# A change to a kernel

A Trainium2 kernel in Tile. Each change is traced through the code before it is run; then its result is given, and at the end why.

## The inputs

From the reference program:

~~~python
D_MODEL = 1024
BATCH = 1
SEQ = 512
DEPTH = 2
N_A_LAYERS = DEPTH // 2
N_B_LAYERS = DEPTH - N_A_LAYERS
EPS = 1e-6
PLE_DIM = 256
D_FF = ((8 * D_MODEL // 3 + 255) // 256) * 256
A_KEY_DIM = 128
A_HEADS = D_MODEL // A_KEY_DIM
A_VAL_DIM = D_MODEL // A_HEADS
A_WIDTH = A_HEADS * A_KEY_DIM
A_CHUNK = 64
B_HEADS = 16
B_NOPE = 128
B_ROPE = 64
B_VDIM = 128
B_Q_LORA = 512
B_KV_LORA = 256
Q_BLOCK = 128
ROPE_THETA = 10000.0
kernel_name = 'yoco_hgrn2_mla_macaron_ple'
_drawn_inputs = setup_inputs
def setup_inputs(seed: int = 0) -> dict:
    key = jax.random.key(seed)
    ks = jax.random.split(key, 24)
    f32 = jnp.float32
    def w(k, shape, fan_in):
        return jax.random.normal(k, shape, f32) * (fan_in ** -0.5)
    def gain(k, shape):
        return 1.0 + 0.02 * jax.random.normal(k, shape, f32)
    offset = jax.random.randint(ks[2], (BATCH, 1), 0, 1024, dtype=jnp.int32)
    positions = offset + jnp.arange(SEQ, dtype=jnp.int32)[None, :]
    return {
        'x': jax.random.normal(ks[0], (BATCH, SEQ, D_MODEL), f32),
        'p': jax.random.normal(ks[1], (DEPTH, BATCH, SEQ, PLE_DIM), f32),
        'positions': positions,
        'norm_gains': gain(ks[3], (DEPTH, 4, D_MODEL)),
        'ffn_w_in': w(ks[4], (DEPTH, 2, D_MODEL, 2 * D_FF), D_MODEL),
        'ffn_w_out': w(ks[5], (DEPTH, 2, D_FF, D_MODEL), D_FF),
        'ple_w_gate': w(ks[6], (DEPTH, D_MODEL, D_MODEL), D_MODEL),
        'ple_w_in': w(ks[7], (DEPTH, PLE_DIM, D_MODEL), PLE_DIM),
        'a_w_in': w(ks[8], (N_A_LAYERS, D_MODEL, 4 * A_WIDTH), D_MODEL),
        'a_lb_logits': 0.1 * jax.random.normal(ks[9], (N_A_LAYERS + 1, A_WIDTH), f32),
        'a_out_gain': gain(ks[10], (N_A_LAYERS, A_VAL_DIM)),
        'a_w_out': w(ks[11], (N_A_LAYERS, A_WIDTH, D_MODEL), A_WIDTH),
        'kv_norm_in': gain(ks[12], (D_MODEL,)),
        'kv_w_down': w(ks[13], (D_MODEL, B_KV_LORA + B_ROPE), D_MODEL),
        'kv_latent_norm': gain(ks[14], (B_KV_LORA,)),
        'kv_w_up': w(ks[15], (B_KV_LORA, B_HEADS * (B_NOPE + B_VDIM)), B_KV_LORA),
        'b_w_dq': w(ks[16], (N_B_LAYERS, D_MODEL, B_Q_LORA), D_MODEL),
        'b_q_norm': gain(ks[17], (N_B_LAYERS, B_Q_LORA)),
        'b_w_uq': w(ks[18], (N_B_LAYERS, B_Q_LORA, B_HEADS * (B_NOPE + B_ROPE)), B_Q_LORA),
        'b_w_out': w(ks[19], (N_B_LAYERS, B_HEADS * B_VDIM, D_MODEL), B_HEADS * B_VDIM),
        'final_norm': gain(ks[20], (D_MODEL,)),
    }
def setup_inputs(seed=0):
    import zlib
    import numpy as np
    out = dict(_drawn_inputs(seed))
    spreads = {}
    factors = {'a_out_gain': 5.632,
     'kv_norm_in': 8.0,
     'kv_latent_norm': 8.0,
     'b_q_norm': 8.0,
     'final_norm': 2.949}
    for name, (base, spread) in spreads.items():
        noise = np.random.default_rng([zlib.crc32(name.encode()), seed]).standard_normal(out[name].shape)
        drawn = base * np.exp(spread * noise) if base else spread * noise
        out[name] = __import__('jax').numpy.asarray(drawn.astype(out[name].dtype))
    for name, factor in factors.items():
        out[name] = (out[name] * factor).astype(out[name].dtype)
    return out
~~~

## The kernel

This version passes the check below. Parts that the changes do not touch are left out, as marked.

~~~python
from contextlib import ExitStack
import numpy as np
import concourse.bass as bass
import concourse.tile as tile
from concourse import mybir
from concourse._compat import with_exitstack
F32 = mybir.dt.float32
F32R = mybir.dt.float32r
I32 = mybir.dt.int32
AF = mybir.ActivationFunctionType
ALU = mybir.AluOpType
AX = mybir.AxisListType
P = 128
T = 512
NT = T // P
D = 1024
KC = D // P
DFF = 2816
NF = DFF // P
NH = NF // 2
A_HEADS = 8
B_HEADS = 16
EPS = 1e-6
WB = 8
STEPS = [1, 4, 16]
MASKED = -(2.0 ** 100)
MAGIC = 12582912.0
TWO_PI_1 = 6.28125
TWO_PI_2 = float(np.float32(2.0 * np.pi - 6.28125).view(np.uint32).__and__(np.uint32(0xFFFFF000)).view(np.float32))
TWO_PI_3 = float(np.float32(2.0 * np.pi - 6.28125 - TWO_PI_2))
PI_LOW = float(np.nextafter(np.float32(np.pi), np.float32(0)))
V_GAIN = 0
V_KVIN = 64
V_FIN = 72
V_LAT = 80
V_QN = 82
V_AOUT = 86
V_LB = 87
V_N = 103
C_ID = 0
C_J = 128
C_MASK = 256
C_FREQ = 768
C_SIGN = 769
C_N = 770
@with_exitstack
def kernel_body(
    ctx: ExitStack,
    tc: tile.TileContext,
    xT: bass.AP,
    pT: bass.AP,
    pos: bass.AP,
    wall: bass.AP,
    vec: bass.AP,
    cst: bass.AP,
    msk: bass.AP,
    outT: bass.AP,
):
    nc = tc.nc
    act, dve, pool, pe = nc.scalar, nc.vector, nc.gpsimd, nc.tensor
    cpool = ctx.enter_context(tc.tile_pool(name="cpool", bufs=1))
    wpool = ctx.enter_context(tc.tile_pool(name="wpool", bufs=1))
    spool = ctx.enter_context(tc.tile_pool(name="spool", bufs=1))
    tpool = ctx.enter_context(tc.tile_pool(name="tpool", bufs=1))
    qpool = ctx.enter_context(tc.tile_pool(name="qpool", bufs=1))
    psum = ctx.enter_context(tc.tile_pool(name="psum", bufs=1, space=bass.MemoryType.PSUM))
    count = [0]
    def name(s):
        count[0] += 1
        return f"{s}{count[0]}"
    def slot(s="s", dt=F32, tag="s"):
        return spool.tile([P, T], dt, tag=tag, bufs=BUFS[tag], name=name(s))
    def tiny(n=4):
        return tpool.tile([P, n], F32, tag="t", bufs=40, name=name("t"))
    def mm_bank():
        return psum.tile([P, T], F32, tag="mm", bufs=4, name=name("mm"))
    def aux_bank():
        return psum.tile([P, T], F32, tag="aux", bufs=4, name=name("aux"))
    BUFS = {"s": 38, "v": 9, "r": 14, "o": 8, "p": 6, "b": 4}
    FETCH_OFF = 200
    EV_OFF = 400
    vc = cpool.tile([P, V_N], F32, name="vc")
    cs = cpool.tile([P, C_N], F32, name="cs")
    ident = cs[:, C_ID : C_ID + P]
    mhalf = cpool.tile([P, NT], F32, name="mhalf")
    dve.memset(mhalf, -0.5)
    ones = cpool.tile([P, 1], F32, name="ones")
    dve.memset(ones, 1.0)
    jmat = cs[:, C_J : C_J + P]
    stream = {"n": 0, "tiles": 0, "ready": [], "now": None}
    def soon(n):
        return tc.high_priority(offset=n)
    def fetch(pieces=1):
        i = stream["tiles"]
        stream["tiles"] += 1
        raw = wpool.tile([P, WB * P], F32, tag="raw", bufs=3, name=name("raw"))
        nc.sync.dma_start(raw, wall[i])
        hi = wpool.tile([P, WB * P], F32R, tag="whi", bufs=3, name=name("whi"))
        lo = wpool.tile([P, WB * P], F32R, tag="wlo", bufs=3, name=name("wlo"))
        n = WB * P // pieces
        for p in range(pieces):
            s = slice(p * n, (p + 1) * n)
            act.copy(hi[:, s], raw[:, s])
            dve.tensor_tensor(out=lo[:, s], in0=raw[:, s], in1=hi[:, s].bitcast(F32), op=ALU.subtract)
        stream["ready"].append((hi, lo))
    def block(n=1):
        j = stream["n"] % WB
        if j == 0:
            if not stream["ready"]:
                with soon(FETCH_OFF if stream["tiles"] > 8 else 0):
                    fetch()
            stream["now"] = stream["ready"].pop(0)
        assert j + n <= WB
        stream["n"] += n
        s = slice(j * P, (j + n) * P)
        return tuple(w[:, s] for w in stream["now"])
    def mm3(out, a, b, first, last):
        pe.matmul(out, a[0], b[0], start=first, stop=False)
        pe.matmul(out, a[0], b[1], start=False, stop=False)
        pe.matmul(out, a[1], b[0], start=False, stop=last)
    def chain(rhs):
        ps = mm_bank()
        n = len(rhs)
        for k in range(n):
            mm3(ps, block(), rhs[k], k == 0, k == n - 1)
        return ps
    def split(src, scale=None, tag="s"):
        hi, lo = slot("hi", F32R, tag), slot("lo", F32R, tag)
        if scale is None:
            act.copy(hi, src)
            dve.tensor_tensor(out=lo, in0=src, in1=hi.bitcast(F32), op=ALU.subtract)
        else:
            act.activation(hi, src, AF.Copy, scale=scale)
            dve.scalar_tensor_tensor(
                out=lo, in0=src, scalar=scale, in1=hi.bitcast(F32), op0=ALU.mult, op1=ALU.subtract
            )
        return hi, lo
    class Stats:
        def __init__(self, n):
            self.n, self.acc, self.seen = n, None, 0
        def add(self, src):
            self.seen += 1
            sq = slot("sq", F32, "r")
            act.activation(sq, src, AF.Square)
            if self.acc is None:
                self.acc = sq
            else:
                eng = dve if self.seen == self.n else pool
                eng.tensor_tensor(out=self.acc, in0=self.acc, in1=sq, op=ALU.add)
        def sums(self):
            return column_sums(self.acc)
        def columns(self, sums=None):
            v, r = tiny(), tiny()
            dve.tensor_scalar(
                out=v, in0=self.sums() if sums is None else sums, scalar1=1.0 / (self.n * P), scalar2=EPS, op0=ALU.mult, op1=ALU.add
            )
            pool.tensor_tensor(out=r, in0=v, in1=mhalf, op=ALU.pow)
            return r
    def column_dots(*srcs):
        pt = aux_bank()
        for j in range(NT):
            for i, src in enumerate(srcs):
                pe.matmul(
                    pt[:, j : j + 1], src[:, j * P : (j + 1) * P], ones[:, 0:1],
                    start=i == 0, stop=i == len(srcs) - 1,
                )
        return pt[:, 0:NT]
    def column_sums(src):
        pt = aux_bank()
        for j in range(NT):
            pe.transpose(pt[:, j * P : (j + 1) * P], src[:, j * P : (j + 1) * P], ident)
        r = tiny()
        dve.tensor_reduce(out=r, in_=pt.rearrange("p (j q) -> p j q", j=NT), axis=AX.X, op=ALU.add)
        return r
    def spread(r):
        pb = aux_bank()
        for j in range(NT):
            pe.transpose(pb[:, j * P : (j + 1) * P], r[:, j : j + 1].to_broadcast([P, P]), ident)
        return pb
    def rows(stats, sums=None):
        r = stats.columns(sums)
        pb = spread(r)
        rb = slot("rb", F32, "b")
        act.copy(rb, pb)
        return r, rb
    x = [slot("x") for _ in range(KC)]
    def load(c):
        nc.sync.dma_start(x[c], xT[c * P : (c + 1) * P, :])
    def gain(col, c):
        return vc[:, col + c : col + c + 1]
    def ffn(xg, rb, post, beside=None, primed=()):
        primed = list(primed)
        for half in range(2):
            hidden = []
            for f in range(NH):
                pg, pu = (primed.pop(0) if primed else chain(xg) for _ in range(2))
                g = slot("g", F32, "r")
                dve.tensor_tensor(out=g, in0=pg, in1=rb, op=ALU.mult)
                act.activation(g, g, AF.Silu)
                pool.tensor_tensor(out=g, in0=g, in1=rb, op=ALU.mult)
                dve.tensor_tensor(out=g, in0=pu, in1=g, op=ALU.mult)
                hidden.append(split(g, None, "o" if f < 4 else "v" if f < 8 else "s"))
                if half == 1 and f == 5 and beside is not None:
                    beside()
            for m in range(KC):
                po = chain(hidden)
                dve.scalar_tensor_tensor(
                    out=x[m], in0=po, scalar=0.5, in1=x[m], op0=ALU.mult, op1=ALU.add
                )
                if half == 1:
                    post(m)
    class Next:
        def __init__(self, cols, stats=True):
            self.cols = cols
            self.xg = [[] for _ in cols]
            self.stats = Stats(KC)
        def __call__(self, m):
            for i, col in enumerate(self.cols):
                self.xg[i].append(split(x[m], gain(col, m)))
            self.stats.add(x[m])
    def gcol(layer, i):
        return V_GAIN + (layer * 4 + i) * KC
    def bounds():
        lbt = tpool.tile([P, 6 * A_HEADS], F32, tag="lb", bufs=1, name="lbt")
        lg0 = vc[:, V_LB : V_LB + A_HEADS]
        lg1 = vc[:, V_LB + A_HEADS : V_LB + 2 * A_HEADS]
        part = [lbt[:, i * A_HEADS : (i + 1) * A_HEADS] for i in range(6)]
        dve.tensor_tensor(out=part[0], in0=lg0, in1=lg1, op=ALU.max)
        dve.tensor_tensor(out=part[1], in0=lg0, in1=part[0], op=ALU.subtract)
        dve.tensor_tensor(out=part[2], in0=lg1, in1=part[0], op=ALU.subtract)
        act.activation(lbt[:, 3 * A_HEADS : 5 * A_HEADS], lbt[:, A_HEADS : 3 * A_HEADS], AF.Exp)
        dve.tensor_tensor(out=part[5], in0=part[3], in1=part[4], op=ALU.add)
        dve.reciprocal(part[0], part[5])
        dve.tensor_tensor(out=part[1], in0=part[3], in1=part[0], op=ALU.mult)
        dve.tensor_scalar(out=part[2], in0=part[1], scalar1=-1.0, scalar2=1.0, op0=ALU.mult, op1=ALU.add)
        return part[1], part[2]
    def hgrn(xg, stats, lower, upper, post):
        rt, rb = rows(stats)
        mk = slot("mk", I32)
        nc.scalar.dma_start(mk[:, 0 : 96 * len(STEPS)], msk)
        outs = [None] * A_HEADS
        place = [(0, 0), (1, 0), (2, 0), (1, 384)]
        def values(p):
            w = [block(2) for _ in range(KC)]
            tiles = []
            for i in range(2):
                pv = mm_bank()
                with soon(EV_OFF):
                    hi, lo = slot("vhi", F32R, "v"), slot("vlo", F32R, "v")
                for n in range(2):
                    j = 2 * i + n
                    cols = slice(256 * n, 256 * n + 256)
                    for k in range(KC):
                        xs = tuple(a[:, j * P : (j + 1) * P] for a in xg[k])
                        mm3(pv[:, cols], xs, w[k], k == 0, k == KC - 1)
                    with soon(EV_OFF):
                        act.activation(hi[:, cols], pv[:, cols], AF.Copy, scale=rt[:, j : j + 1])
                        dve.scalar_tensor_tensor(
                            out=lo[:, cols], in0=pv[:, cols], scalar=rt[:, j : j + 1], in1=hi[:, cols].bitcast(F32),
                            op0=ALU.mult, op1=ALU.subtract,
                        )
                tiles.append((hi, lo))
            return [
                [
                    tuple(a[:, 256 * (j % 2) + P * e : 256 * (j % 2) + P * e + P] for a in tiles[j // 2])
                    for j in range(NT)
                ]
                for e in range(2)
            ]
        def keys(h):
            pf = chain(xg)
            pq = chain(xg)
            with soon(EV_OFF):
                f, k, q, run = slot("f"), slot("k"), slot("q"), slot("T")
                dve.tensor_tensor(out=f, in0=pf, in1=rb, op=ALU.mult)
                dve.scalar_tensor_tensor(
                    out=q, in0=pq, scalar=float(P) ** -0.5, in1=rb, op0=ALU.mult, op1=ALU.mult
                )
                act.activation(k, f, AF.Sigmoid, scale=-1.0)
                act.activation(f, f, AF.Sigmoid)
                pool.tensor_scalar(
                    out=f, in0=f, scalar1=upper[:, h : h + 1], scalar2=lower[:, h : h + 1], op0=ALU.mult, op1=ALU.add
                )
                pool.tensor_scalar(out=k, in0=k, scalar1=upper[:, h : h + 1], scalar2=1.0, op0=ALU.mult, op1=ALU.mult)
                decay, at = [], 0
                def room(n, c):
                    nonlocal at
                    at += n
                    return run[:, at - n : at].rearrange("p (b c) -> p b c", c=c)
# ... lines 290 to 307 left out
        def recur(res, f, k, q, decay, v):
# ... lines 309 to 317 left out
            qq = qpool.tile([P, 2 * T], F32, tag="qq", bufs=2, name=name("qq"))
# ... lines 319 to 371 left out
            def double(t, m):
                nb = T // (2 * m)
                qd = q.rearrange("p (b h m) -> p b h m", h=2, m=m)
                kd = k.rearrange("p (b h m) -> p b h m", h=2, m=m)
                dve.tensor_tensor(
                    out=qd[:, :, 1, :], in0=qd[:, :, 1, :], in1=t[:, :, 0:1].to_broadcast([P, nb, m]), op=ALU.mult
                )
                pool.tensor_tensor(
                    out=kd[:, :, 0, :], in0=kd[:, :, 0, :], in1=t[:, :, 1:2].to_broadcast([P, nb, m]), op=ALU.mult
                )
# ... lines 382 to 432 left out
        def gate(h):
            pg = chain(xg)
            with soon(EV_OFF):
                g = slot("g", F32, "s")
                dve.tensor_tensor(out=g, in0=pg, in1=rb, op=ALU.mult)
                act.activation(g, g, AF.Sigmoid)
            return g
        def finish(h, o1, sg):
            dve.scalar_tensor_tensor(
                out=o1, in0=o1, scalar=vc[:, V_AOUT : V_AOUT + 1], in1=sg, op0=ALU.mult, op1=ALU.mult
            )
            outs[h] = split(o1, None, "o")
        def project(half):
            for m in range(KC):
                po = chain(outs[4 * half : 4 * half + 4])
                with soon(EV_OFF):
                    dve.tensor_tensor(out=x[m], in0=po, in1=x[m], op=ALU.add)
                    if half == 1:
                        post(m)
# ... lines 452 to 472 left out
        project(1)
    def embed(layer):
        pp = []
        for c in range(2):
            raw = slot("p", F32, "r")
            nc.scalar.dma_start(raw, pT[layer, c * P : (c + 1) * P, :])
            pp.append(split(raw, None, "p"))
        return pp
    def ple(xg, pp, rb, post, n=KC):
        emb = []
        for m in range(KC):
            ps = chain(pp)
            e = slot("e", F32, "o")
            act.copy(e, ps)
            emb.append(e)
        for m in range(n):
            pg = chain(xg)
            g = slot("g", F32, "s")
            dve.tensor_tensor(out=g, in0=pg, in1=rb, op=ALU.mult)
            act.activation(g, g, AF.Sigmoid)
            dve.tensor_tensor(out=g, in0=g, in1=emb[m], op=ALU.mult)
            dve.tensor_tensor(out=x[m], in0=x[m], in1=g, op=ALU.add)
            post(m)
        return emb
    def last(xg, pp, rb):
        scaled, stats, halves = [], Stats(KC - 1), []
        def post(m):
            stats.add(x[m])
            o = slot("xf")
            act.activation(o, x[m], AF.Copy, scale=gain(V_FIN, m))
            scaled.append(o)
        m = KC - 1
        emb = ple(xg, pp, rb, post, m)
        w = [block() for _ in range(KC)]
        half = T // 2
        for h in range(2):
            s = slice(h * half, (h + 1) * half)
            pg = mm_bank()
            for k in range(KC):
                mm3(pg[:, 0:half], w[k], tuple(a[:, s] for a in xg[k]), k == 0, k == KC - 1)
            g = slot("g", F32, "v")[:, 0:half]
            dve.tensor_tensor(out=g, in0=pg[:, 0:half], in1=rb[:, s], op=ALU.mult)
            act.activation(g, g, AF.Sigmoid)
            dve.tensor_tensor(out=g, in0=g, in1=emb[m][:, s], op=ALU.mult)
            dve.tensor_tensor(out=g, in0=x[m][:, s], in1=g, op=ALU.add)
            sq = slot("sq", F32, "r")[:, 0:half]
            act.activation(sq, g, AF.Square)
            sums = aux_bank()
            js = range(h * NT // 2, (h + 1) * NT // 2)
            for j in js:
                c = slice(j * P, (j + 1) * P)
                pe.matmul(sums[:, j : j + 1], stats.acc[:, c], ones, start=True, stop=False)
                pe.matmul(sums[:, j : j + 1], sq[:, c.start - s.start : c.stop - s.start], ones, start=False, stop=True)
            v, q = tiny(2), tiny(2)
            act.activation(v, sums[:, js[0] : js[-1] + 1], AF.Copy, scale=1.0 / D, bias=EPS)
            pool.tensor_tensor(out=q, in0=v, in1=mhalf[:, 0:2], op=ALU.pow)
            r = aux_bank()[:, 0:half]
            for n in range(2):
                pe.transpose(r[:, n * P : (n + 1) * P], q[:, n : n + 1].to_broadcast([P, P]), ident)
            halves.append((s, g, r))
        for s, g, r in halves:
            view = outT[:, s].rearrange("(i c p) t -> i p c t", c=2, p=P)
            for i in range(KC // 2):
                o = slot("o").rearrange("p (c t) -> p c t", c=2)
                for c in range(2):
                    n = 2 * i + c
                    if n == m:
                        dve.scalar_tensor_tensor(
                            out=o[:, c], in0=g, scalar=gain(V_FIN, m), in1=r, op0=ALU.mult, op1=ALU.mult
                        )
                    else:
                        dve.tensor_tensor(out=o[:, c], in0=scaled[n][:, s], in1=r, op=ALU.mult)
                nc.sync.dma_start(view[i], o)
    def rotary():
        pi_ = slot("pos", I32, "r")
        nc.scalar.dma_start(pi_, pos.to_broadcast([P, T]))
        pf = slot("posf", F32, "r")
        dve.tensor_copy(pf, pi_)
        ang = slot("ang", F32, "r")
        dve.tensor_scalar(
            out=ang, in0=pf, scalar1=cs[:, C_FREQ : C_FREQ + 1], scalar2=None, op0=ALU.mult
        )
        def nearest(src, unit):
            t, k = slot("t", F32, "r"), slot("k", F32, "r")
            dve.tensor_scalar(out=t, in0=src, scalar1=1.0 / unit, scalar2=MAGIC, op0=ALU.mult, op1=ALU.add)
            dve.tensor_scalar(out=k, in0=t, scalar1=-MAGIC, scalar2=unit, op0=ALU.add, op1=ALU.mult)
            return k
        kt = slot("kt", F32, "r")
        dve.tensor_scalar(out=kt, in0=ang, scalar1=1.0 / (2.0 * np.pi), scalar2=None, op0=ALU.mult)
        kn = nearest(kt, 1.0)
        kh = nearest(kn, 2048.0)
        kl = slot("kl", F32, "r")
        dve.tensor_tensor(out=kl, in0=kn, in1=kh, op=ALU.subtract)
        r = ang
        for c in (TWO_PI_1, TWO_PI_2, TWO_PI_3):
            for kk in (kh, kl):
                new = slot("r", F32, "r")
                dve.scalar_tensor_tensor(out=new, in0=kk, scalar=-c, in1=r, op0=ALU.mult, op1=ALU.add)
                r = new
        rc = slot("rc", F32, "r")
        dve.tensor_scalar(out=rc, in0=r, scalar1=PI_LOW, scalar2=-PI_LOW, op0=ALU.min, op1=ALU.max)
        ra, rq = slot("ra", F32, "r"), slot("rq", F32, "r")
        dve.scalar_tensor_tensor(out=ra, in0=rc, scalar=-1.0, in1=rc, op0=ALU.mult, op1=ALU.max)
        dve.tensor_scalar(
            out=rq, in0=ra, scalar1=-1.0, scalar2=float(np.float32(np.pi / 2)), op0=ALU.mult, op1=ALU.add
        )
        sin, cos = slot("sin", F32, "p"), slot("cos", F32, "p")
        act.activation(sin, rc, AF.Sin)
        act.activation(cos, rq, AF.Sin)
        return sin, cos
    class Shared:
        def __init__(self):
            self.banks = [aux_bank() for _ in range(3)]
            self.xk = {}
        def take(self, c):
            self.xk[c] = split(x[c], gain(V_KVIN, c))
        def add(self, c):
            xk = self.xk.pop(c)
            for m in range(3):
                mm3(self.banks[m], block(), xk, c == 0, c == KC - 1)
        def finish(self, rb):
            self.st = Stats(2)
            self.lat = []
            for m in range(2):
                c = slot("c")
                dve.tensor_tensor(out=c, in0=self.banks[m], in1=rb, op=ALU.mult)
                self.st.add(c)
                self.lat.append(c)
            self.kr = slot("kr")
            dve.tensor_tensor(out=self.kr, in0=self.banks[2], in1=rb, op=ALU.mult)
    def shared(sh, sin, cos):
        st, lat, kr = sh.st, sh.lat, sh.kr
        tab = slot("tab")
        pool.tensor_scalar(out=tab[0:64, :], in0=cos[0:64, :], scalar1=1.0, scalar2=1.0, op0=ALU.mult, op1=ALU.mult)
        pool.tensor_scalar(
            out=tab[64:128, :], in0=sin[64:128, :], scalar1=cs[64:128, C_SIGN : C_SIGN + 1], scalar2=1.0,
            op0=ALU.mult, op1=ALU.mult,
        )
        kt = slot("kt")
        dve.tensor_tensor(out=kt, in0=kr, in1=tab, op=ALU.mult)
        pj = aux_bank()
        pe.matmul(pj, jmat, kt, start=True, stop=True)
        krope = split(pj)
        _, rc = rows(st)
        cn = []
        for m in range(2):
            c = slot("cn")
            dve.scalar_tensor_tensor(
                out=c, in0=lat[m], scalar=gain(V_LAT, m), in1=rc, op0=ALU.mult, op1=ALU.mult
            )
            cn.append(split(c))
        return cn, krope
    def mla(xg, stats, cn, krope, sin, cos, post):
        _, rb = rows(stats)
        st = Stats(4)
        cq = []
        for m in range(4):
            ps = chain(xg)
            c = slot("cq")
            dve.tensor_tensor(out=c, in0=ps, in1=rb, op=ALU.mult)
            st.add(c)
            cq.append(split(c, gain(V_QN, m)))
        rq = st.columns()
        sc = tiny()
        dve.tensor_scalar(out=sc, in0=rq, scalar1=float(192.0 ** -0.5), scalar2=None, op0=ALU.mult)
        def rope(group):
            pa, pb = chain(cq), chain(cq)
            qa, qb, ta, tb = (slot("rt", F32, "p") for _ in range(4))
            act.copy(qa, pa)
            act.copy(qb, pb)
            dve.tensor_tensor(out=ta, in0=qa, in1=cos, op=ALU.mult)
            pool.tensor_tensor(out=tb, in0=qb, in1=sin, op=ALU.mult)
            dve.tensor_tensor(out=ta, in0=ta, in1=tb, op=ALU.subtract)
            h1, l1 = split(ta, None, "b")
            dve.tensor_tensor(out=qb, in0=qb, in1=cos, op=ALU.mult)
            pool.tensor_tensor(out=qa, in0=qa, in1=sin, op=ALU.mult)
            dve.tensor_tensor(out=qb, in0=qb, in1=qa, op=ALU.add)
            h2, l2 = split(qb, None, "b")
            res = []
            for j in range(4):
                d = slot("qr", F32R)
                s = slice(32 * j, 32 * j + 32)
                for i, src in enumerate((h1, h2, l1, l2)):
                    nc.sync.dma_start(d[32 * i : 32 * i + 32, :].bitcast(F32), src[s, :].bitcast(F32))
                res.append(d)
            return res
        def values(p):
            w = [block(2) for _ in range(2)]
            tiles = []
            for i in range(2):
                pv = mm_bank()
                for n in range(2):
                    j = 2 * i + n
                    for k in range(2):
                        ck = tuple(a[:, j * P : (j + 1) * P] for a in cn[k])
                        mm3(pv[:, 256 * n : 256 * n + 256], ck, w[k], k == 0, k == 1)
                tiles.append(split(pv, None, "v"))
            return [
                [
                    tuple(a[:, 256 * (j % 2) + P * e : 256 * (j % 2) + P * e + P] for a in tiles[j // 2])
                    for j in range(NT)
                ]
                for e in range(2)
            ]
        def scores(qr):
            pk = chain(cn)
            kk = split(pk)
            pq = chain(cq)
            qq = split(pq)
            pt = [slot("P", F32, "r") for _ in range(3)]
            where = [(1, 384), (2, 0), (1, 0), (0, 0)]
            den = tiny()
            res = []
            for i in range(NT):
                w = (i + 1) * P
                qs = slice(i * P, w)
                ps = aux_bank()
                s = ps[:, 0:w]
                mm3(s, (qq[0][:, qs], qq[1][:, qs]), (kk[0][:, 0:w], kk[1][:, 0:w]), True, False)
                pe.matmul(s, qr[:, qs], krope[0][:, 0:w], start=False, stop=False)
                pe.matmul(s, qr[:, qs], krope[1][:, 0:w], start=False, stop=True)
                b, o = where[i]
                p = pt[b][:, o : o + w]
                mx, nb = tiny(1), tiny(1)
                dve.tensor_tensor_reduce(
                    out=p, in0=s, in1=cs[:, C_MASK + T - w : C_MASK + T], scale=1.0, scalar=-3.0e38,
                    op0=ALU.add, op1=ALU.max, accum_out=mx,
                )
                dve.tensor_scalar(
                    out=nb, in0=mx, scalar1=sc[:, i : i + 1], scalar2=-1.0, op0=ALU.mult, op1=ALU.mult
                )
                act.activation(p, p, AF.Exp, bias=nb, scale=sc[:, i : i + 1], accum_out=den[:, i : i + 1])
                rl = tiny(1)
                dve.reciprocal(rl, den[:, i : i + 1])
                pool.tensor_scalar(out=p, in0=p, scalar1=rl, scalar2=1.0, op0=ALU.mult, op1=ALU.mult)
                res.append(p)
            return res
        def weigh(prob, v):
            place = [(0, 0), (1, 0), (2, 0), (1, 384)]
            banks = [aux_bank() for _ in range(3)]
            for i in range(NT):
                for j in range(i + 1):
                    b, o = place[j]
                    o += (i - j) * P
                    pe.transpose(banks[b][:, o : o + P], prob[i][:, j * P : (j + 1) * P], ident)
            at = []
            for b, w in ((0, 512), (1, 512), (2, 256)):
                hi, lo = slot("ph", F32R, "r"), slot("pl", F32R, "r")
                act.copy(hi[:, 0:w], banks[b][:, 0:w])
                dve.tensor_tensor(
                    out=lo[:, 0:w], in0=banks[b][:, 0:w], in1=hi[:, 0:w].bitcast(F32), op=ALU.subtract
# ... lines 724 to 731 left out
        outs = []
        def project(n, part):
            pair = outs[2 * n : 2 * n + 2]
            for m in range(part * KC // 2, (part + 1) * KC // 2):
                po = chain(pair[::-1] if n < B_HEADS // 2 - 1 else pair)
                dve.tensor_tensor(out=x[m], in0=po, in1=x[m], op=ALU.add)
                if n == B_HEADS // 2 - 1:
                    post(m)
        qr, vals = rope(0), values(0)
        last = None
        for h in range(B_HEADS):
            ahead = h < B_HEADS - 1
            rotated, value = qr[h % 4], vals[h % 2]
            if h % 4 == 3 and ahead:
                qr = rope(h // 4 + 1)
            if h % 2 == 1 and ahead:
                vals = values(h // 2 + 1)
            pr = scores(rotated)
            if last is not None:
                outs.append(weigh(*last))
            last = (pr, value)
# ... lines 753 to 755 left out
        outs.append(weigh(*last))
        for part in range(2):
            project(B_HEADS // 2 - 1, part)
    first = Next([gcol(0, 0)])
    primed, heads = [mm_bank() for _ in range(4)], []
    def prime(c, *ks):
        for k in ks:
            w = tuple(a[:, k * P : (k + 1) * P] for a in heads[c])
            mm3(primed[c], w, first.xg[0][k], k == 0, k == KC - 1)
    def head(pieces=1):
        fetch(pieces)
        heads.append(stream["ready"].pop(0))
        stream["n"] += WB
    with tc.manual_schedule(engines={mybir.EngineType.SP, mybir.EngineType.PE}):
        nc.sync.dma_start(vc, vec)
        load(0)
        first(0)
        head(4)
        prime(0, 0)
        for m in range(1, KC):
            load(m)
            first(m)
            if m == 2:
                head(2)
                prime(0, 1, 2)
                prime(1, 0, 1, 2)
            if m == 4:
                head(2)
                for c in range(2):
                    prime(c, 3, 4)
                prime(2, *range(5))
            if m == 5:
                nc.sync.dma_start(cs, cst)
            if m > 4:
                for c in range(3):
                    if m < KC - 1:
                        prime(c, m)
        sums = first.stats.sums()
        for c in range(3):
            prime(c, KC - 1)
        head()
        rb = rows(first.stats, sums)[1]
        prime(3, *range(KC))
    tables, held = [], []
    n1 = Next([gcol(0, 1)])
    def prepare():
        tables.extend(rotary())
        tables.extend(bounds())
    ffn(first.xg[0], rb, n1, prepare, primed)
    sin, cos, lower, upper = tables
    n2 = Next([gcol(0, 2)])
    hgrn(n1.xg[0], n1.stats, lower, upper, n2)
    n3 = Next([gcol(0, 3)])
    ffn(n2.xg[0], rows(n2.stats)[1], n3, lambda: held.append(embed(0)))
    n4 = Next([gcol(1, 0)])
    rb = rows(n3.stats)[1]
    sh = Shared()
    def both(m):
        n4(m)
        sh.take(m)
        if m > 0:
            sh.add(m - 1)
    ple(n3.xg[0], held[0], rb, both)
    sh.add(KC - 1)
    rb = rows(n4.stats)[1]
    sh.finish(rb)
    cn, krope = shared(sh, sin, cos)
    n5 = Next([gcol(1, 1)])
    ffn(n4.xg[0], rb, n5)
    n6 = Next([gcol(1, 2)])
    mla(n5.xg[0], n5.stats, cn, krope, sin, cos, n6)
    n7 = Next([gcol(1, 3)])
    ffn(n6.xg[0], rows(n6.stats)[1], n7, lambda: held.append(embed(1)))
    last(n7.xg[0], held[1], rows(n7.stats)[1])
def _blocks(w):
    k, m = w.shape
    return w.reshape(k // P, P, m // P, P).transpose(2, 0, 1, 3).reshape(-1, P, P)
def _rows(w):
    k, m = w.shape
    return w.reshape(k // P, P, m // P, P).transpose(0, 2, 1, 3).reshape(-1, P, P)
def _stream(i):
    out = []
    def ffn(l, n):
        wi = i["ffn_w_in"][l, n]
        wo = i["ffn_w_out"][l, n]
        for half in range(2):
            for f in range(half * NH, half * NH + NH):
                out.append(_blocks(wi[:, f * P : (f + 1) * P]))
                out.append(_blocks(wi[:, DFF + f * P : DFF + (f + 1) * P]))
            out.append(_blocks(wo[half * NH * P : (half + 1) * NH * P]))
    def ple(l, beside=None):
        out.append(_blocks(i["ple_w_in"][l]))
        for m in range(KC):
            out.append(_blocks(i["ple_w_gate"][l][:, m * P : (m + 1) * P]))
            if beside is not None and m > 0:
                out.append(_blocks(beside[(m - 1) * P : m * P]))
        if beside is not None:
            out.append(_blocks(beside[(KC - 1) * P :]))
    ffn(0, 0)
    wa = i["a_w_in"][0]
    wq, wf, wi, wg = (wa[:, n * D : (n + 1) * D] for n in range(4))
    wo = i["a_w_out"][0]
    def head(w, h, n=1):
        return w[:, h * P : (h + n) * P]
    pairs = A_HEADS // 2
    for p in range(-1, pairs):
        if p < pairs - 1:
            out.append(_rows(head(wi, 2 * p + 2, 2)))
            for h in (2 * p + 2, 2 * p + 3):
                out.append(_blocks(head(wf, h)))
                out.append(_blocks(head(wq, h)))
        if p > 0:
            out.extend(_blocks(head(wg, 2 * p - 2 + e)) for e in range(2))
        if p == pairs - 1:
            out.extend(_blocks(head(wg, 2 * p + e)) for e in range(2))
    out.append(_blocks(wo[: 4 * P]))
    out.append(_blocks(wo[4 * P :]))
    ffn(0, 1)
    wd = i["kv_w_down"]
    x1, x2 = wd[:, 256:288], wd[:, 288:320]
    ple(0, np.concatenate([wd[:, :256], x1, x2, x2, x1], axis=1))
    ffn(1, 0)
    out.append(_blocks(i["b_w_dq"][0]))
    wq = i["b_w_uq"][0].reshape(512, B_HEADS, 192)
    wk = i["kv_w_up"].reshape(256, B_HEADS, 256)
    wo = i["b_w_out"][0]
    def turned(g):
        g = slice(4 * g, 4 * g + 4)
        out.append(_blocks(wq[:, g, 128:160].reshape(512, P)))
        out.append(_blocks(wq[:, g, 160:192].reshape(512, P)))
    def valued(p):
        out.append(_rows(wk[:, 2 * p : 2 * p + 2, 128:].reshape(256, 2 * P)))
    turned(0)
    valued(0)
    def project(n, part):
        a, b, c = 2 * n * P, (2 * n + 1) * P, (2 * n + 2) * P
        rows = [wo[a:b], wo[b:c]]
        if n < B_HEADS // 2 - 1:
            rows = rows[::-1]
        out.append(_blocks(np.concatenate(rows, axis=0)[:, part * D // 2 : (part + 1) * D // 2]))
    for h in range(B_HEADS):
        ahead = h < B_HEADS - 1
        if h % 4 == 3 and ahead:
            turned(h // 4 + 1)
        if h % 2 == 1 and ahead:
            valued(h // 2 + 1)
        out.append(_blocks(wk[:, h, :128]))
        out.append(_blocks(wq[:, h, :128]))
        if h > 2:
            project((h - 1) // 2 - 1, 1 - h % 2)
    project(B_HEADS // 2 - 2, 1)
    for part in range(2):
        project(B_HEADS // 2 - 1, part)
    ffn(1, 1)
    ple(1)
    w = np.concatenate(out, axis=0)
    n = w.shape[0]
    assert n % WB == 0
    return np.ascontiguousarray(w.reshape(n // WB, WB, P, P).transpose(0, 2, 1, 3)).reshape(n // WB, P, WB * P)
def _constants():
    c = np.zeros((P, C_N), np.float32)
# ... lines 917 to 921 left out
    c[:, C_FREQ] = np.tile(freq, 4)
# ... lines 923 to 927 left out
        first = 4 * m * (t // (3 * m)) + m * (t % (3 * m) // m)
        masks.append(((s >= first) & (s < first + m)).astype(np.int32))
    return c, np.concatenate(masks, axis=1)
def _columns(v):
    return np.ascontiguousarray(np.asarray(v).reshape(-1, P).T)
def kernel(**inputs):
# ... lines 934 to 959 left out
    args = [
        nc.dram_tensor(f"in_{k}", a.shape, mybir.dt.from_np(a.dtype), kind="ExternalInput").ap()
        for k, a in arrays.items()
    ]
    args.append(nc.dram_tensor("out_0_dram", (D, T), F32, kind="ExternalOutput").ap())
# ... lines 965 to 969 left out
~~~

## The check

Each version is built for the chip and then run in the instruction-level simulator with its race detector on. The run must end, and the outputs must be finite and agree with the reference within bounds. A version can fail by a data race, a semaphore race, a deadlock, NaN or inf, wrong values, a read of memory that it has not written, or a refusal by the build. The simulator fills memory that was never written with NaN and refuses most reads of bytes that still belong to an earlier tile. Tile gives a tile its slot at its first write; tiles of one tag take their slots in the order in which the code first writes them, while other ready work may be reordered; a deadlock over slots is found when the kernel is built.

## Change 1, to the kernel above

~~~diff
--- before.py
+++ after.py
@@ -17,7 +17,9 @@
 KC = D // P
 DFF = 2816
 NF = DFF // P
-NH = NF // 2
+GROUPS = [(0, 8), (8, 16), (16, 22)]
+PLAIN = 2
+HT = T // 2
 A_HEADS = 8
 B_HEADS = 16
 EPS = 1e-6
@@ -76,7 +78,7 @@
         return psum.tile([P, T], F32, tag="mm", bufs=4, name=name("mm"))
     def aux_bank():
         return psum.tile([P, T], F32, tag="aux", bufs=4, name=name("aux"))
-    BUFS = {"s": 38, "v": 9, "r": 14, "o": 8, "p": 6, "b": 4}
+    BUFS = {"s": 42, "v": 8, "r": 9, "o": 8, "p": 6, "b": 2}
     FETCH_OFF = 200
     EV_OFF = 400
     vc = cpool.tile([P, V_N], F32, name="vc")
@@ -90,11 +92,11 @@
     stream = {"n": 0, "tiles": 0, "ready": [], "now": None}
     def soon(n):
         return tc.high_priority(offset=n)
-    def fetch(pieces=1):
-        i = stream["tiles"]
-        stream["tiles"] += 1
-        raw = wpool.tile([P, WB * P], F32, tag="raw", bufs=3, name=name("raw"))
+    def raw_tile(i):
+        raw = wpool.tile([P, WB * P], F32, tag="raw", bufs=5, name=name("raw"))
         nc.sync.dma_start(raw, wall[i])
+        return raw
+    def halves_of(raw, pieces=1):
         hi = wpool.tile([P, WB * P], F32R, tag="whi", bufs=3, name=name("whi"))
         lo = wpool.tile([P, WB * P], F32R, tag="wlo", bufs=3, name=name("wlo"))
         n = WB * P // pieces
@@ -102,7 +104,11 @@
             s = slice(p * n, (p + 1) * n)
             act.copy(hi[:, s], raw[:, s])
             dve.tensor_tensor(out=lo[:, s], in0=raw[:, s], in1=hi[:, s].bitcast(F32), op=ALU.subtract)
-        stream["ready"].append((hi, lo))
+        return hi, lo
+    def fetch(pieces=1):
+        i = stream["tiles"]
+        stream["tiles"] += 1
+        stream["ready"].append(halves_of(raw_tile(i), pieces))
     def block(n=1):
         j = stream["n"] % WB
         if j == 0:
@@ -188,26 +194,130 @@
         nc.sync.dma_start(x[c], xT[c * P : (c + 1) * P, :])
     def gain(col, c):
         return vc[:, col + c : col + c + 1]
-    def ffn(xg, rb, post, beside=None, primed=()):
+    def mixes(nx):
+        col, xg = nx.cols[0], nx.xg[0]
+        res = []
+        for i in range(KC // 2):
+            be, bo = slot("be", F32, "r"), slot("bo", F32, "r")
+            for b, m in ((be, 2 * i), (bo, 2 * i + 1)):
+                pool.tensor_scalar(out=b, in0=x[m], scalar1=gain(col, m), scalar2=1.0, op0=ALU.mult, op1=ALU.mult)
+            ta, tb = slot("ta", F32, "r"), slot("tb", F32, "r")
+            one, two = slice(0, HT), slice(HT, T)
+            dve.tensor_tensor(out=ta[:, one], in0=be[:, one], in1=be[:, two], op=ALU.subtract)
+            dve.tensor_tensor(out=ta[:, two], in0=bo[:, two], in1=be[:, two], op=ALU.subtract)
+            dve.scalar_tensor_tensor(
+                out=tb[:, one], in0=ta[:, one], scalar=-1.0, in1=bo[:, two], op0=ALU.mult, op1=ALU.subtract
+            )
+            dve.scalar_tensor_tensor(
+                out=tb[:, two], in0=tb[:, one], scalar=-1.0, in1=bo[:, one], op0=ALU.mult, op1=ALU.subtract
+            )
+            sa, sb = split(ta), split(tb)
+            e, o = xg[2 * i], xg[2 * i + 1]
+            res.append([
+                tuple(a[:, t] for a in part)
+                for part, t in ((e, one), (o, one), (o, two), (sb, two), (sa, one), (sb, one), (sa, two))
+            ])
+        return [[r[n] for r in res] for n in range(7)]
+    def product(out, w, b, first):
+        for e in range(2):
+            for i in range(KC // 2):
+                s = slice((4 * e + i) * P, (4 * e + i + 1) * P)
+                o = out[:, e * HT : (e + 1) * HT]
+                for n, (u, v) in enumerate(((0, 0), (0, 1), (1, 0))):
+                    pe.matmul(
+                        o, w[u][:, s], b[i][v], start=first and e + i + n == 0, stop=False, skip_group_check=True
+                    )
+    def pair(b, rb):
+        n = stream["tiles"]
+        stream["tiles"] += 4
+        stream["n"] += 4 * WB
+        assert not stream["ready"] and stream["n"] % WB == 0
+        two = lambda a: a.rearrange("p (f t) -> p f t", f=2)
+        rbt = [rb[:, h * HT : (h + 1) * HT].unsqueeze(1).to_broadcast([P, 2, HT]) for h in range(2)]
+        g = qpool.tile([P, 2 * T], F32, tag="qq", bufs=2, name=name("g"))
+        gt = [g.rearrange("p (f h t) -> p f h t", f=2, h=2)[:, :, h, :] for h in range(2)]
+        def summed(i, j):
+            raw = raw_tile(n + i)
+            nc.gpsimd.dma_start(raw, wall[n + j], accum_op=ALU.add)
+            return raw
+        with soon(FETCH_OFF):
+            ra = raw_tile(n)
+            w = halves_of(ra)
+        bx = aux_bank()
+        product(bx, w, b[0], True)
+        e1 = mm_bank()
+        with soon(EV_OFF):
+            act.copy(e1, bx)
+        with soon(FETCH_OFF):
+            rs = summed(2, 3)
+            w = halves_of(rs)
+        bz = aux_bank()
+        product(bz, w, b[4], True)
+        s5 = slot("s5", F32, "r")
+        with soon(EV_OFF):
+            act.copy(s5, bz)
+        with soon(FETCH_OFF):
+            dve.tensor_tensor(out=ra, in0=rs, in1=ra, op=ALU.add)
+            w = halves_of(ra)
+        product(bx, w, b[5], False)
+        e2 = mm_bank()
+        with soon(EV_OFF):
+            dve.tensor_tensor(out=e2, in0=bx, in1=s5, op=ALU.add)
+        with soon(FETCH_OFF):
+            rc = raw_tile(n + 1)
+            w = halves_of(rc)
+        product(e1, w, b[1], False)
+        with soon(EV_OFF):
+            dve.tensor_tensor(out=gt[0], in0=two(e1), in1=rbt[0], op=ALU.mult)
+        with soon(FETCH_OFF):
+            w = halves_of(summed(0, 2))
+        product(bx, w, b[6], False)
+        e3 = mm_bank()
+        with soon(EV_OFF):
+            act.copy(e3, bx)
+            dve.tensor_tensor(out=s5, in0=bx, in1=s5, op=ALU.add)
+        with soon(FETCH_OFF):
+            dve.tensor_tensor(out=rc, in0=ra, in1=rc, op=ALU.add)
+            w = halves_of(rc)
+        product(e2, w, b[2], False)
+        with soon(EV_OFF):
+            dve.tensor_tensor(out=gt[1], in0=two(e2), in1=rbt[1], op=ALU.mult)
+            act.activation(g, g, AF.Silu)
+        with soon(FETCH_OFF):
+            w = halves_of(raw_tile(n + 3))
+        product(e3, w, b[3], False)
+        with soon(EV_OFF):
+            for h, u in ((1, s5), (0, e3)):
+                dve.scalar_tensor_tensor(out=gt[h], in0=two(u), scalar=-1.0, in1=gt[h], op0=ALU.mult, op1=ALU.mult)
+        return [g[:, f * T : (f + 1) * T] for f in range(2)]
+    def ffn(nx, rb, post, beside=None, primed=()):
         primed = list(primed)
-        for half in range(2):
+        xg, b = nx.xg[0], None
+        for lo, hi in GROUPS:
             hidden = []
-            for f in range(NH):
-                pg, pu = (primed.pop(0) if primed else chain(xg) for _ in range(2))
-                g = slot("g", F32, "r")
-                dve.tensor_tensor(out=g, in0=pg, in1=rb, op=ALU.mult)
-                act.activation(g, g, AF.Silu)
-                pool.tensor_tensor(out=g, in0=g, in1=rb, op=ALU.mult)
-                dve.tensor_tensor(out=g, in0=pu, in1=g, op=ALU.mult)
-                hidden.append(split(g, None, "o" if f < 4 else "v" if f < 8 else "s"))
-                if half == 1 and f == 5 and beside is not None:
-                    beside()
+            def keep(h):
+                hidden.append(split(h, None, "o" if len(hidden) < 4 else "v"))
+            for f in range(lo, hi):
+                if f < PLAIN:
+                    pg, pu = (primed.pop(0) if primed else chain(xg) for _ in range(2))
+                    g = slot("g", F32, "r")
+                    dve.tensor_tensor(out=g, in0=pg, in1=rb, op=ALU.mult)
+                    act.activation(g, g, AF.Silu)
+                    dve.tensor_tensor(out=g, in0=pu, in1=g, op=ALU.mult)
+                    keep(g)
+                    if f == 0:
+                        b = mixes(nx)
+                elif f % 2 == 0:
+                    for h in pair(b, rb):
+                        keep(h)
+                    if f == 18 and beside is not None:
+                        beside()
             for m in range(KC):
                 po = chain(hidden)
-                dve.scalar_tensor_tensor(
-                    out=x[m], in0=po, scalar=0.5, in1=x[m], op0=ALU.mult, op1=ALU.add
-                )
-                if half == 1:
+                t = slot("t", F32, "r")
+                dve.scalar_tensor_tensor(out=t, in0=po, scalar=0.5, in1=rb, op0=ALU.mult, op1=ALU.mult)
+                dve.tensor_tensor(out=x[m], in0=t, in1=x[m], op=ALU.add)
+                if hi == NF:
                     post(m)
     class Next:
         def __init__(self, cols, stats=True):
@@ -643,11 +753,11 @@
             dve.tensor_tensor(out=ta, in0=qa, in1=cos, op=ALU.mult)
             pool.tensor_tensor(out=tb, in0=qb, in1=sin, op=ALU.mult)
             dve.tensor_tensor(out=ta, in0=ta, in1=tb, op=ALU.subtract)
-            h1, l1 = split(ta, None, "b")
+            h1, l1 = split(ta)
             dve.tensor_tensor(out=qb, in0=qb, in1=cos, op=ALU.mult)
             pool.tensor_tensor(out=qa, in0=qa, in1=sin, op=ALU.mult)
             dve.tensor_tensor(out=qb, in0=qb, in1=qa, op=ALU.add)
-            h2, l2 = split(qb, None, "b")
+            h2, l2 = split(qb)
             res = []
             for j in range(4):
                 d = slot("qr", F32R)
@@ -801,12 +911,12 @@
     def prepare():
         tables.extend(rotary())
         tables.extend(bounds())
-    ffn(first.xg[0], rb, n1, prepare, primed)
+    ffn(first, rb, n1, prepare, primed)
     sin, cos, lower, upper = tables
     n2 = Next([gcol(0, 2)])
     hgrn(n1.xg[0], n1.stats, lower, upper, n2)
     n3 = Next([gcol(0, 3)])
-    ffn(n2.xg[0], rows(n2.stats)[1], n3, lambda: held.append(embed(0)))
+    ffn(n2, rows(n2.stats)[1], n3, lambda: held.append(embed(0)))
     n4 = Next([gcol(1, 0)])
     rb = rows(n3.stats)[1]
     sh = Shared()
@@ -821,11 +931,11 @@
     sh.finish(rb)
     cn, krope = shared(sh, sin, cos)
     n5 = Next([gcol(1, 1)])
-    ffn(n4.xg[0], rb, n5)
+    ffn(n4, rb, n5)
     n6 = Next([gcol(1, 2)])
     mla(n5.xg[0], n5.stats, cn, krope, sin, cos, n6)
     n7 = Next([gcol(1, 3)])
-    ffn(n6.xg[0], rows(n6.stats)[1], n7, lambda: held.append(embed(1)))
+    ffn(n6, rows(n6.stats)[1], n7, lambda: held.append(embed(1)))
     last(n7.xg[0], held[1], rows(n7.stats)[1])
 def _blocks(w):
     k, m = w.shape
@@ -838,11 +948,14 @@
     def ffn(l, n):
         wi = i["ffn_w_in"][l, n]
         wo = i["ffn_w_out"][l, n]
-        for half in range(2):
-            for f in range(half * NH, half * NH + NH):
-                out.append(_blocks(wi[:, f * P : (f + 1) * P]))
-                out.append(_blocks(wi[:, DFF + f * P : DFF + (f + 1) * P]))
-            out.append(_blocks(wo[half * NH * P : (half + 1) * NH * P]))
+        sides = [_blocks(wi[:, c : c + DFF]).reshape(NF, KC, P, P) for c in (0, DFF)]
+        for lo, hi in GROUPS:
+            for f in range(lo, hi):
+                if f < PLAIN:
+                    out.extend(side[f] for side in sides)
+                elif f % 2 == 0:
+                    out.extend(side[f + e, odd::2] for side in sides for odd in range(2) for e in range(2))
+            out.append(_blocks(wo[lo * P : hi * P]))
     def ple(l, beside=None):
         out.append(_blocks(i["ple_w_in"][l]))
         for m in range(KC):
~~~

### Trace

1. The diff by hunk.
   - Constants: `NH` goes; `GROUPS` (0,8),(8,16),(16,22), `PLAIN = 2` and `HT = 256` come.
   - `BUFS`: s 38→42, v 9→8, r 14→9, b 4→2.
   - `fetch` splits into `raw_tile` (tag raw, 3→5 bufs) and `halves_of` (whi, wlo).
   - New `mixes` (tag r scratch, tag s results), `product` (matmuls without a stop) and `pair` (4 weight tiles, an accumulating DMA, aux and mm banks, tags qq and r).
   - `ffn` is rewritten: three groups, `rb` applied after the out projection, hidden tiles in o and v.
   - `rope` moves its two splits from tag b to tag s.
   - The calls pass the `Next` object.
   - `_stream` reorders the ffn weights.

2. Weight order. For f = 2 the stream emits `side[f + e, odd::2]` with side outermost, then odd, then e. Tile n holds the even K blocks of the gate (Ge) for f and f+1, n+1 the odd ones (Go), n+2 is Ue, n+3 is Uo. Each has 2×4 = 8 blocks, one `WB` tile, and `product` takes block `4 * e + i`. This agrees. A group has 8, 8 or 6 features: the out projection takes 8·8 or 6·8 blocks, whole tiles, so `stream["n"] % WB == 0` holds at every `pair`. Plain features take 8 blocks per chain.

3. Is the algebra right? With halves E1, E2, O1, O2: b0=E1, b1=O1, b2=O2, b4=E1−E2, b6=O2−E2, b5=E2−E1−O2, b3=E1−E2+O2−O1. Let S=Ue+Uo.
   - e1 = Ge·E1 + Go·O1, the first gate half.
   - bx after two products = Ge·E1 − (S+Ge)(E1−E2+O2), and s5 = S(E1−E2). Their sum is Ge·E2 − (S+Ge)O2; adding (S+Ge+Go)·O2 leaves Ge·E2 + Go·O2.
   - Adding (Ge+Ue)(O2−E2) to bx gives −Ue·E1 − Uo(E1−E2+O2). Then e3 adds Uo·b3: −Ue·E1 − Uo·O1. The new s5 is −Ue·E2 − Uo·O2.
   - The final `scalar=-1.0` restores both signs.

   The missing `rb` on the up side returns in `in0=po, scalar=0.5, in1=rb`. `rb` varies by token only, so it commutes with the projection. The values are right.

4. PSUM bits. In `product(bx, w, b[0], True)` only e=i=n=0 has start. The PSUM page of the Trainium skill says this clears the whole bank's bits, so columns 256–511 are overwritten at e=1 and accumulate afterwards. For e1, e2 and e3 the seed is written by ScalarE or VectorE and every matmul has start false, so the bits must already be set. That page says such writes leave the bits alone. Each ffn first runs four full 512-column chains (f = 0, 1; the four primed banks in the first ffn). If these occupy all four mm slots, every bit is set; in the first ffn they plainly do, as all four are live at once. In later ffns this rests on slot rotation, though a long run of full chains precedes each. No fault is established here.

5. Accumulating DMA. `nc.gpsimd.dma_start(raw, wall[n + j], accum_op=ALU.add)` is on the GpSimd queue, where the DMA page of the Trainium skill places accumulation. It writes the same tile as the earlier load, so Tile inserts the wait. Raw tiles per pair: ra, rs, rc, the sum and n+3, five allocations, with ra last read in `in0=ra, in1=rc`. Five slots suffice.

6. Tags o, v, r and b. Eight hidden features take 4·2 = 8 of o and 4·2 = 8 of v: exactly full. `rotary` first writes pos, posf, ang, kt, t, k, t, k, kl: nine, and the next needs pos's slot, already free. Tag b: the ple `rb` dies before `rc` in `shared` needs a slot, leaving `rb` of n4 and `rc`. These counts close.

7. Tag s. What is live when `mixes` runs?
   - x: `x = [slot("x") for _ in range(KC)]`, 8 slots, alive to the end.
   - xg: `self.xg[i].append(split(x[m], gain(col, m)))`, 8 pairs, 16 slots. e and o are referenced in `res`, so all remain needed until the last `pair`.
   - `mixes`: `sa, sb = split(ta), split(tb)`, default tag s, four slots per i, 16 in all, read until the pair at f = 20.

   That makes 40 for the first ffn, against 42. New splits in `post` come only after the last pair, when the 32 are free. The first, second and fourth ffn fit on the printed tiles.

8. The third, `ffn(n4, rb, n5)`, follows `cn, krope = shared(sh, sin, cos)`. There `krope = split(pj)` takes 2 slots of s and `cn.append(split(c))` takes 2·2 = 4. Both are passed to `mla(n5.xg[0], n5.stats, cn, krope, ...)`, which comes after this ffn, so none is released during it. Could tab, kt, lat, kr or the unsplit cn inflate the count instead? Those die inside `shared` and are not counted.

   Live before `mixes`: 8 + 16 + 6 = 30. The trips i = 0, 1, 2 add 4 each: 34, 38, 42. Trip i = 3 needs four more, reaching 46 of 42.

9. Can anything free a slot for i = 3? x never dies. The xg pairs are read by `pair` as b0, b1 and b2, and each `product` loops `for i in range(KC // 2)`, so a pair also needs the b3–b6 entries of i = 3. The mix tiles of i = 0..2 wait on those same pairs. cn and krope wait on `mla`, whose xg is built from x after this ffn's last group. So the split of i = 3 waits on readers that wait on that split: a closed cycle on every schedule. The old code had 30 plus 6 hidden splits in s (f = 8..10), 36 of 38, which is consistent with its passing.

10. Remaining places. `rope` in s comes after the mixes are gone; parts of `mla` are left out, so its full count is not formed. Space: s +4, v −1, r −5, b −2 is −4 tiles of 2 KiB, while raw adds 2 of 4 KiB: no net growth. Operands of `mixes` on GpSimd are in SBUF, and each VectorE instruction in `pair` has at most one PSUM input.

11. Weighing: the arithmetic, weight order and DMA ordering hold, and the reliance on PSUM bits is at most a possible fault. The shortage in tag s is certain on every schedule and is met while the kernel is built, before any run. The forecast is a slot deadlock in the third ffn.

Verdict before the run: it deadlocks (chance of passing: 4 in 100).

### Result

The version deadlocked.

~~~text
DeadlockException: Deadlock detected!
Tile whi1757_10900 (needed by I-10902, InstTensorCopy from kernel.py::105) is waiting for a slot of tag 'whi' of pool 'wpool' (bufs=3); all of that tag's slots are held by whi1743_10772, whi1747_10804, whi1754_10868.
Tile raw1783_11100 (needed by I-11101, InstDMACopy from kernel.py::97) is waiting for a slot of tag 'raw' of pool 'wpool' (bufs=5); all of that tag's slots are held by raw1750_10834, raw1759_10930, raw1767_10971, raw1772_11004, raw1780_11069.
Tile hi1721_10657 (needed by I-10659, InstTensorCopy from kernel.py::136) is waiting for a slot of tag 's' of pool 'spool' (bufs=42); all of that tag's slots are held by hi1570_10024, hi1580_10070, hi1593_10132, hi1603_10188, hi1616_10250, hi1626_10306, hi1636_10362, hi1649_10424, hi1668_10489, hi1677_10513, hi1680_10519, hi1697_10603, hi1699_10607, hi1705_10621, hi1707_10625, hi1713_10639, hi1715_10643, lo1571_10025, lo1581_10071, lo1594_10133, lo1604_10189, lo1617_10251, lo1627_10307, lo1637_10363, lo1650_10425, lo1669_10490, lo1678_10514, lo1681_10520, lo1698_10604, lo1700_10608, lo1706_106 [cut]
If the tiles on a line above must be live at the same time, raise bufs= for their tag or give some of them another tag.
  line 1078, in kernel: with tile.TileContext(nc, schedule_with_timeline_sim=True) as tc:
~~~

## Trying a fix

Steps 8 and 9 found this: `hi1721` is the `sa` split of i = 3, refused at `bufs=42`. The printed list is cut, but its count fits their 42 of 46. The `whi` and `raw` lines are prefetch waiting behind it. Four more `s` slots must come from existing space.

~~~diff
--- before.py
+++ after.py
@@ -79,5 +79,5 @@
     def aux_bank():
         return psum.tile([P, T], F32, tag="aux", bufs=4, name=name("aux"))
-    BUFS = {"s": 42, "v": 8, "r": 9, "o": 8, "p": 6, "b": 2}
+    BUFS = {"s": 46, "v": 8, "r": 9, "o": 8, "p": 6, "b": 2}
     FETCH_OFF = 200
     EV_OFF = 400
@@ -94,5 +94,5 @@
         return tc.high_priority(offset=n)
     def raw_tile(i):
-        raw = wpool.tile([P, WB * P], F32, tag="raw", bufs=5, name=name("raw"))
+        raw = wpool.tile([P, WB * P], F32, tag="raw", bufs=3, name=name("raw"))
         nc.sync.dma_start(raw, wall[i])
         return raw
~~~

Forty-six slots hold 30 + 16 tiles. Four more of 2 KiB are paid for by two fewer `raw` tiles of 4 KiB, so the total stays. Three suffice in `pair`: `ra`, `rs`, `rc`; the next sum takes the slot of `rs` once it is split and added into `ra`. Remaining risks are `mla` with `r` at 9, where `pt` plus `weigh` fill all nine, and the seeded PSUM sums, not yet run. Chance of passing: 70 in 100.

The patched version passed the check.

The patched version builds and passes, so the slot cycle is gone and the check's values hold; it was not run on a chip. The patch cures the fault for the check. It gives up two of the five `raw` slots, part of the change: fewer weight loads can be in flight ahead of `pair`. The new products, their order and `mixes` stay. The two edits were not tested apart. No other printed place needs mending.

## Why change 1 failed

A slot is freed only when the last access to its tile, read or write, is done, so a tag needs as many slots as tiles that must live together; the build's message says that all slots of tag `s` are held. Before the change the same `ffn` put only 6 hidden tiles in `s` beside the 30 kept, 36 under 38, and each hidden tile was freed by the out projection of its own half.

On a chip. The build stops while the instructions are being ordered, so no program exists and nothing reaches a chip.

The trace in hindsight. Steps 7 to 9 decided it, with the right cause and count.

Step 4 left open the bits under `e1`, `e2` and `e3` in later ffns, which rest partly on slot rotation. The patched version keeps those lines and passed the simulator, which follows the written-bits.

Step 10 left the count of `mla` open because of omitted lines; the patched version built with 46 slots in `s` and 9 in `r`. Step 5's five `raw` slots suffice, and the patched version shows that three do too.

To carry over. When a change adds tiles to a shared tag that live across a whole phase, count at each call of that phase the tiles earlier code keeps for later phases; here only the ffn that runs while `cn` and `krope` wait for `mla` overflowed.
